# A change to a kernel

A Trainium2 kernel in Tile for eight cores. Each change is traced through the code before it is run; then its result is given, and at the end why.

## The inputs

From the reference program:

~~~python
D_MODEL = 1024
BATCH = 1
SEQ = 4096
DEPTH = 1
CHUNK = 64
N_LEFT_CHUNKS = 8
BAND = (N_LEFT_CHUNKS + 1) * CHUNK
MIX_WIDTH = D_MODEL
ATTN_WIDTH = MIX_WIDTH // 2
HEAD_DIM = 64
N_HEADS = ATTN_WIDTH // HEAD_DIM
REL_CLIP = 256
POOL_WIDTH = MIX_WIDTH - ATTN_WIDTH
POOL_WINDOWS = (2, 4, 8, 16)
N_POOL_GROUPS = len(POOL_WINDOWS)
POOL_GROUP = POOL_WIDTH // N_POOL_GROUPS
IN_WIDTH = 3 * ATTN_WIDTH + POOL_WIDTH + MIX_WIDTH
EPS = 1e-6
NEG_INF = -1e30
kernel_name = "hybrid_chunk_attn_pool_block"
_drawn_inputs = setup_float32
def setup_float32(seed: int = 0) -> dict:
    key = jax.random.key(0)
    ks = jax.random.split(key, 12)
    f32 = jnp.float32
    x = jax.random.normal(ks[0], (BATCH, SEQ, D_MODEL), f32)
    c = jax.random.normal(ks[1], (BATCH, D_MODEL), f32)
    norm_g = 1.0 + 0.02 * jax.random.normal(ks[2], (DEPTH, D_MODEL), f32)
    w_ada = 0.5 * D_MODEL ** -0.5 * jax.random.normal(ks[3], (DEPTH, D_MODEL, 3 * D_MODEL), f32)
    b_ada = 0.02 * jax.random.normal(ks[4], (DEPTH, 3 * D_MODEL), f32)
    w_in = D_MODEL ** -0.5 * jax.random.normal(ks[5], (DEPTH, D_MODEL, IN_WIDTH), f32)
    q_norm_g = 1.0 + 0.02 * jax.random.normal(ks[6], (DEPTH, HEAD_DIM), f32)
    k_norm_g = 1.0 + 0.02 * jax.random.normal(ks[7], (DEPTH, HEAD_DIM), f32)
    rel_bias = 0.5 * jax.random.normal(ks[8], (DEPTH, N_HEADS, 2 * REL_CLIP + 1), f32)
    w_pool = POOL_GROUP ** -0.5 * jax.random.normal(ks[9], (DEPTH, N_POOL_GROUPS, POOL_GROUP, POOL_GROUP), f32)
    pool_scale = 1.0 + 0.02 * jax.random.normal(ks[10], (DEPTH, POOL_WIDTH), f32)
    w_out = MIX_WIDTH ** -0.5 * jax.random.normal(ks[11], (DEPTH, MIX_WIDTH, D_MODEL), f32)
    return {"x": x, "c": c, "norm_g": norm_g, "w_ada": w_ada, "b_ada": b_ada,
            "w_in": w_in, "q_norm_g": q_norm_g, "k_norm_g": k_norm_g,
            "rel_bias": rel_bias, "w_pool": w_pool, "pool_scale": pool_scale,
            "w_out": w_out}
def setup_float32(seed=0):
    import zlib
    import numpy as np
    out = dict(_drawn_inputs(seed))
    spreads = {}
    factors = {'norm_g': 7.117,
     'b_ada': 3.612,
     'q_norm_g': 8.0,
     'k_norm_g': 8.0,
     'rel_bias': 6.399,
     'pool_scale': 8.0}
    for name, (base, spread) in spreads.items():
        noise = np.random.default_rng([zlib.crc32(name.encode()), seed]).standard_normal(out[name].shape)
        drawn = base * np.exp(spread * noise) if base else spread * noise
        out[name] = __import__('jax').numpy.asarray(drawn.astype(out[name].dtype))
    for name, factor in factors.items():
        out[name] = (out[name] * factor).astype(out[name].dtype)
    return out
def setup_inputs():
    return {k: jnp.asarray(v).astype(jnp.bfloat16) for k, v in setup_float32(0).items()}
~~~

## The kernel

This version passes the check below.

~~~python
import ml_dtypes
import numpy as np
import concourse.bass as bass
from concourse import mybir
from concourse.libnrt import (
    PhysicalAddress,
    get_dma_mask_from_physical,
    logical_to_physical_core_id,
)
from concourse.masks import make_identity
BF = mybir.dt.bfloat16
F32 = mybir.dt.float32
ACT = mybir.ActivationFunctionType
ALU = mybir.AluOpType
AX = mybir.AxisListType
POOL = mybir.EngineType.Pool
SP = mybir.EngineType.SP
N_ARMS = 512
WINDOWS = (2, 4, 8, 16)
EPS = 1e-6
MASKED = -1e30
def input_shard_spec():
    every = ("core_a", "core_b", "hbm")
    return {
        "x": (None, every, None),
        "w_ada": (None, None, every),
        "b_ada": (None, every),
    }
def _band_tables():
    s = np.arange(128)[:, None]
    t = np.arange(128)[None, :]
    t16 = np.arange(16)[None, :]
    body = np.zeros((128, 4, 128), np.float32)
    first = np.zeros((128, 4, 128), np.float32)
    prev = np.zeros((128, 4, 16), np.float32)
    for g, w in enumerate(WINDOWS):
        inside = (s <= t) & (s > t - w)
        body[:, g] = inside / w - (s == t)
        first[:, g] = inside / np.minimum(t + 1, w) - (s == t)
        prev[:, g] = ((s - 128) > (t16 - w)) / w
    flat = lambda a: a.reshape(128, -1)
    ordinary = np.concatenate([flat(body), flat(prev), np.zeros((128, 2))], axis=1)
    rank0 = np.concatenate(
        [flat(first), flat(prev) * 0, np.full((128, 2), MASKED)], axis=1
    )
    per_rank = np.stack([rank0] + [ordinary] * 7)
    return per_rank.astype(ml_dtypes.bfloat16), ordinary.astype(ml_dtypes.bfloat16)
def _targets(arm):
    rank = arm.logical % 8
    base = arm.logical - rank
    phys = [
        logical_to_physical_core_id(base + r, arm.node_id_4 & 1, trn_type="TRN2")
        for r in range(8)
    ]
    return rank, phys
def _engines(phys, src, dst):
    return get_dma_mask_from_physical(phys[src], phys[dst])
def kernel(tc, ins, outs):
    nc = tc.nc
    out = outs[0]
    x, w_in, w_out = ins["x"], ins["w_in"], ins["w_out"]
    per_rank_np, ordinary_np = _band_tables()
    per_rank_tab = nc.inline_tensor(per_rank_np, name="band_first")
    ordinary_tab = nc.inline_tensor(ordinary_np, name="band_rest")
    ext_dram = nc.dram_tensor("bias_ext", [8, 768], BF)
    recv = [nc.dram_tensor(f"recv{i}", [8, 128, 1024], BF) for i in range(4)]
    arm_phys = [logical_to_physical_core_id(r, 0, trn_type="TRN2") for r in range(8)]
    into0 = sum(bin(_engines(arm_phys, r, 0)).count("1") for r in range(1, 8))
    from contextlib import ExitStack
    with ExitStack() as es:
        cst = es.enter_context(tc.tile_pool(name="cst", bufs=1))
        big = es.enter_context(tc.tile_pool(name="big", bufs=1))
        wk = es.enter_context(tc.tile_pool(name="wk", bufs=2))
        sm = es.enter_context(tc.tile_pool(name="sm", bufs=4))
        att = es.enter_context(tc.tile_pool(name="att", bufs=3))
        psS = es.enter_context(tc.psum_pool(name="psS", bufs=2))
        psA = es.enter_context(tc.psum_pool(name="psA", bufs=2))
        psT = es.enter_context(tc.psum_pool(name="psT", bufs=2))
        def trt(shape, dt):
            return psT.tile(shape, dt, name="tr", tag="tr")
        def acct(shape, dt=F32):
            return psA.tile(shape, dt, name="acc", tag="acc")
        def st():
            return psS.tile([128, 1024], F32, name="S", tag="S")
        ident = cst.tile([128, 128], BF, name="ident")
        flip = cst.tile([128, 128], BF, name="flip")
        stage = cst.tile([64, 128], BF, name="stage")
        cols = cst.tile([128, 32], F32, name="cols")
        colsb = cst.tile([128, 8], BF, name="colsb")
        wada = cst.tile([128, 8, 384], BF, name="wada")
        bada = cst.tile([1, 384], BF, name="bada")
        modrow = cst.tile([1, 384], F32, name="modrow")
        every = cst.tile([1, 8, 384], F32, name="every")
        ones_f = cst.tile([1, 128], F32, name="ones_f")
        eps_t = cst.tile([128, 1], F32, name="eps_t")
        modc = cst.tile([128, 16], F32, name="modc")
        G = cst.tile([128, 8], F32, name="G")
        qg = cst.tile([128, 1], F32, name="qg")
        gate_b = cst.tile([128, 1024], F32, name="gate_b")
        bandF = cst.tile([128, 578], BF, name="bandF")
        bandR = cst.tile([128, 578], BF, name="bandR")
        ext = cst.tile([8, 768], BF, name="ext")
        rb = cst.tile([8, 513], BF, name="rb")
        wpool = cst.tile([128, 4, 128], BF, name="wpool")
        xt = big.tile([128, 4, 1024], BF, name="xt")
        hT = big.tile([128, 8, 512], BF, name="hT")
        win = big.tile([128, 8, 3072], BF, name="win")
        wout = big.tile([128, 8, 1024], BF, name="wout")
        kvo = big.tile([128, 2, 4, 512], BF, name="kvo")
        kvh = big.tile([128, 2, 4, 512], BF, name="kvh")
        qz = big.tile([128, 4, 2, 512], BF, name="qz")
        szT = big.tile([128, 8, 512], BF, name="szT")
        u = big.tile([128, 4, 512], BF, name="u")
        uh = big.tile([128, 512], BF, name="uh")
        yT = big.tile([128, 8, 512], BF, name="yT")
        bias = big.tile([128, 8, 640], BF, name="bias")
        kTo, vo = kvo[:, 0], kvo[:, 1]
        kTh, vh = kvh[:, 0], kvh[:, 1]
        nc.scalar.dma_start(out=stage[0:8, :], in_=ins["c"][0].rearrange("(a p) -> a p", p=128))
        nc.sync.dma_start(out=wada[:, 0:4, :], in_=ins["w_ada"][0, 0:512].rearrange("(k p) c -> p k c", p=128))
        nc.sync.dma_start(out=wada[:, 4:8, :], in_=ins["w_ada"][0, 512:1024].rearrange("(k p) c -> p k c", p=128))
        nc.gpsimd.memset(uh[:], 0.0)
        make_identity(nc, ident[:])
        nc.gpsimd.memset(flip[:], 0.0)
        nc.gpsimd.affine_select(out=flip[:], in_=flip[:], compare_op=ALU.not_equal, fill=1.0, base=-127, pattern=[[1, 128]], channel_multiplier=1)
        nc.vector.memset(ones_f[:], 1.0)
        nc.vector.memset(eps_t[:], EPS)
        for i in range(4):
            nc.sync.dma_start(out=xt[:, i, :], in_=x[0, i * 128:(i + 1) * 128, :])
        nc.scalar.dma_start(out=stage[8:16, :], in_=ins["norm_g"][0].rearrange("(a p) -> a p", p=128))
        nc.scalar.dma_start(out=stage[16:20, :], in_=ins["pool_scale"][0].rearrange("(a p) -> a p", p=128))
        nc.gpsimd.dma_start(out=bada[:], in_=ins["b_ada"][:, :])
        for half in range(2):
            nc.gpsimd.dma_start(out=stage[20:21, half * 64:(half + 1) * 64], in_=ins["q_norm_g"][:, :])
            nc.gpsimd.dma_start(out=stage[21:22, half * 64:(half + 1) * 64], in_=ins["k_norm_g"][:, :])
        def load_win(c0, n):
            nc.sync.dma_start(
                out=win[:, :, c0:c0 + n],
                in_=w_in[0, :, c0:c0 + n].rearrange("(k p) c -> p k c", p=128),
            )
        load_win(512, 512)
        load_win(1024, 512)
        load_win(0, 512)
        load_win(1536, 512)
        load_win(2048, 512)
        load_win(2560, 512)
        nc.scalar.dma_start(out=rb[:], in_=ins["rel_bias"][0])
        nc.sync.dma_start(out=wout[:], in_=w_out[0].rearrange("(k p) c -> p k c", p=128))
        nc.scalar.dma_start(out=wpool[:], in_=ins["w_pool"][0].rearrange("g i o -> i g o"))
        pid = nc.sync.partition_id()
        nc.sync.dma_start(out=bandF[:], in_=per_rank_tab[bass.ds(pid, 1), :, :].rearrange("a p c -> (a p) c"))
        nc.sync.dma_start(out=bandR[:], in_=ordinary_tab[:, :])
        nc.gpsimd.tensor_copy(out=ext[:, 0:383], in_=rb[:, 0:1].to_broadcast([8, 383]))
        nc.gpsimd.tensor_copy(out=ext[:, 383:767], in_=rb[:, 0:384])
        nc.gpsimd.memset(ext[:, 767:768], 0.0)
        nc.scalar.dma_start(out=ext_dram[:, :], in_=ext[:])
        nc.scalar.dma_start(out=bias[:], in_=bass.AP(ext_dram, 0, [[1, 128], [768, 8], [1, 640]]))
        nc.gpsimd.memset(bias[64:128, :, 576:640], MASKED)
        nc.gpsimd.memset(bias[0:64, :, 0:64], MASKED)
        shared = [every[:], kvh[:], uh[:]] + [r[:, :, :] for r in recv]
        cc = es.enter_context(
            tc.collective(replica_groups=[list(range(8))], shared_outs=shared, sems=6)
        )
        s_mod, s_halo = cc.sems[0], cc.sems[1]
        s_out = cc.sems[2:6]
        nc.gpsimd.memset(qz[64:128, :, 0, :], 0.0)
        nc.gpsimd.memset(qz[0:64, :, 1, :], 0.0)
        pc = trt([128, 1024], BF)
        nc.tensor.transpose(pc[:, 0:22], stage[0:22, :], ident[0:22, 0:22])
        nc.vector.tensor_copy(out=cols[:, 0:22], in_=pc[:, 0:22])
        nc.vector.tensor_copy(out=colsb[:], in_=pc[:, 0:8])
        nc.vector.scalar_tensor_tensor(out=qg[:], in0=cols[:, 20:21], scalar=0.125, in1=cols[:, 21:22], op0=ALU.mult, op1=ALU.mult)
        pm = acct([128, 512])
        for k in range(8):
            nc.tensor.matmul(pm[0:1, 0:384], lhsT=colsb[:, k:k + 1], rhs=wada[:, k, :], start=k == 0, stop=k == 7)
        nc.vector.tensor_tensor(out=modrow[:], in0=pm[0:1, 0:384], in1=bada[:], op=ALU.add)
        inc = cc.remote_dma_broadcast_einops(every[:], modrow[:], remote_sem=s_mod, repeat="R p f -> S p R f")
        cc.wait_inc(s_mod, inc, acquire=[every[:]])
        flat = every[:].rearrange("p r f -> p (r f)")
        pmc = trt([128, 512], F32)
        for b in range(16):
            nc.tensor.matmul(pmc[:, b:b + 1], lhsT=flat[:, b * 128:(b + 1) * 128], rhs=ones_f[:, 0:1], start=True, stop=True)
        nc.vector.tensor_copy(out=modc[:], in_=pmc[:, 0:16])
        nc.vector.scalar_tensor_tensor(out=G[:], in0=modc[:, 8:16], scalar=1.0, in1=cols[:, 8:16], op0=ALU.add, op1=ALU.mult)
        xn = []
        for i in range(4):
            junk = wk.tile([128, 1024], BF, name="junk", tag="jk")
            ss = sm.tile([128, 1], F32, name="ss")
            nc.scalar.activation(out=junk[:], in_=xt[:, i, :], func=ACT.Square, accum_out=ss[:])
            sd = sm.tile([128, 1], F32, name="sd")
            nc.scalar.activation(out=sd[:], in_=ss[:], func=ACT.Sqrt, scale=1.0 / 1024, bias=eps_t[:])
            rs = sm.tile([128, 1], F32, name="rs")
            nc.vector.reciprocal(out=rs[:], in_=sd[:])
            xi = wk.tile([128, 1024], BF, name="xn", tag="xo", bufs=4)
            nc.vector.tensor_scalar(out=xi[:], in0=xt[:, i, :], scalar1=rs[:], scalar2=None, op0=ALU.mult)
            xn.append(xi)
        for k in range(8):
            tp = trt([128, 1024], BF)
            for i in range(4):
                nc.tensor.transpose(tp[:, i * 128:(i + 1) * 128], xn[i][:, k * 128:(k + 1) * 128], ident[:])
            if k % 2 == 0:
                nc.vector.tensor_scalar(out=hT[:, k, :], in0=tp[:, 0:512], scalar1=G[:, k:k + 1], scalar2=modc[:, k:k + 1], op0=ALU.mult, op1=ALU.add)
            else:
                nc.scalar.activation(out=hT[:, k, :], in_=tp[:, 0:512], func=ACT.Identity, scale=G[:, k:k + 1], bias=modc[:, k:k + 1])
        for h in range(2):
            pg = acct([128, 512])
            nc.tensor.matmul(pg[:], lhsT=ones_f[:], rhs=flat[:, 2048 + h * 512:2048 + (h + 1) * 512], start=True, stop=True)
            nc.scalar.copy(out=gate_b[:, h * 512:(h + 1) * 512], in_=pg[:])
        for m in range(8):
            nc.gpsimd.tensor_tensor(out=wout[:, m, :], in0=wout[:, m, :], in1=gate_b[:], op=ALU.mult)
        def proj_rows(ps, i, c0):
            for k in range(8):
                nc.tensor.matmul(ps, lhsT=hT[:, k, i * 128:(i + 1) * 128], rhs=win[:, k, c0:c0 + 512], start=k == 0, stop=k == 7)
        def rows_to_cols(n, reverse):
            if not reverse:
                tp = trt([128, 1024], BF)
                for m in range(4):
                    nc.tensor.transpose(tp[:, m * 128:(m + 1) * 128], n[:, m * 128:(m + 1) * 128], ident[:])
                return tp
            tp = trt([128, 512], F32)
            for m in range(4):
                nc.tensor.matmul(tp[:, m * 128:(m + 1) * 128], lhsT=n[:, m * 128:(m + 1) * 128], rhs=flip[:], start=True, stop=True)
            return tp
        def head_norm(ps, reverse=False):
            sq = wk.tile([128, 512], F32, name="sq", tag="jk")
            nc.scalar.activation(out=sq[:], in_=ps, func=ACT.Square)
            ss = sm.tile([128, 8], F32, name="hss")
            nc.vector.tensor_reduce(out=ss[:], in_=sq[:].rearrange("p (h d) -> p h d", d=64), axis=AX.X, op=ALU.add)
            sd = sm.tile([128, 8], F32, name="hsd")
            nc.scalar.activation(out=sd[:], in_=ss[:], func=ACT.Sqrt, scale=1.0 / 64, bias=eps_t[:])
            rs = sm.tile([128, 8], F32, name="hrs")
            nc.vector.reciprocal(out=rs[:], in_=sd[:])
            n = wk.tile([128, 512], BF, name="hn")
            nc.vector.tensor_tensor(
                out=n[:].rearrange("p (h d) -> p h d", d=64),
                in0=ps.rearrange("p (h d) -> p h d", d=64),
                in1=rs[:].unsqueeze(2).to_broadcast([128, 8, 64]),
                op=ALU.mult,
            )
            return rows_to_cols(n, reverse)
        for i in range(4):
            s = st()
            proj_rows(s[:, 0:512], i, 512)
            proj_rows(s[:, 512:1024], i, 1024)
            tp = head_norm(s[:, 0:512])
            nc.vector.tensor_copy(out=kTo[:, :, i * 128:(i + 1) * 128], in_=tp[:, 0:512].rearrange("p (m t) -> p m t", m=4))
            nc.scalar.copy(out=vo[:, i, :], in_=s[:, 512:1024])
        for i in (3, 2, 1, 0):
            s = st()
            proj_rows(s[:, 0:512], i, 1536)
            proj_rows(s[:, 512:1024], i, 0)
            nc.scalar.copy(out=u[:, i, :], in_=s[:, 0:512])
            if i == 3:
                for arm in tc.SwitchCoreId([POOL], n=N_ARMS):
                    rank, phys = _targets(arm)
                    dst = (rank + 1) % 8
                    mask = _engines(phys, rank, dst)
                    one = mask & -mask
                    pa = PhysicalAddress.from_phys(phys[dst])
                    rid, pnc = arm.pa.rid, pa.pnc
                    cc.remote_dma_fused([
                        bass.RemoteDMATransfer(
                            dma_engine_mask=mask ^ one, srcs=[kvo[:]],
                            dsts=[bass.Dst(kvh[:], rid=rid, pnc=pnc, write_sem=s_halo.sem)]),
                        bass.RemoteDMATransfer(
                            dma_engine_mask=one, srcs=[u[112:128, 3, :]],
                            dsts=[bass.Dst(uh[112:128, :], rid=rid, pnc=pnc, write_sem=s_halo.sem)]),
                    ])
                    src = (rank - 1) % 8
                    cc.wait_inc(s_halo, bin(_engines(phys, src, rank)).count("1"), acquire=[kvh[:], uh[:]])
            tp = head_norm(s[:, 512:1024], reverse=True)
            for hh in range(2):
                nc.vector.tensor_scalar(
                    out=qz[hh * 64:(hh + 1) * 64, :, hh, i * 128:(i + 1) * 128],
                    in0=tp[hh * 64:(hh + 1) * 64, 0:512].rearrange("p (m t) -> p m t", m=4),
                    scalar1=qg[hh * 64:(hh + 1) * 64, :], scalar2=None, op0=ALU.mult)
        for i in range(4):
            s = st()
            for half in range(2):
                c0 = 2048 + (2 * i + half) * 128
                for k in range(8):
                    nc.tensor.matmul(s[:, half * 512:(half + 1) * 512], lhsT=win[:, k, c0:c0 + 128], rhs=hT[:, k, :], start=k == 0, stop=k == 7)
            nc.scalar.activation(out=szT[:, 2 * i:2 * i + 2, :], in_=s[:].rearrange("p (a t) -> p a t", a=2), func=ACT.Silu)
        for g in range(4):
            mp = acct([128, 512])
            ch = slice(g * 128, (g + 1) * 128)
            for i in (3, 2, 1, 0):
                band = bandF if i == 0 else bandR
                before = uh[:, ch] if i == 0 else u[:, i - 1, ch]
                nc.tensor.matmul(mp[:, i * 128:(i + 1) * 128], lhsT=u[:, i, ch], rhs=band[:, g * 128:(g + 1) * 128], start=True, stop=False)
                nc.tensor.matmul(mp[:, i * 128:i * 128 + 16], lhsT=before, rhs=band[:, 512 + g * 16:512 + (g + 1) * 16], start=False, stop=True)
            mix = wk.tile([128, 512], BF, name="mix")
            nc.scalar.copy(out=mix[:], in_=mp[:])
            yp = acct([128, 512])
            nc.tensor.matmul(yp[:], lhsT=wpool[:, g, :], rhs=mix[:], start=True, stop=True)
            nc.vector.scalar_tensor_tensor(out=yT[:, 4 + g, :], in0=yp[:], scalar=cols[:, 16 + g:17 + g], in1=szT[:, 4 + g, :], op0=ALU.mult, op1=ALU.mult)
        order = (3, 2, 1, 0)
        for n_done, i in enumerate(order):
            t_new = 3 - i
            nc.vector.tensor_scalar(
                out=bias[:, :, t_new * 128:(t_new + 1) * 128], in0=bias[:, :, t_new * 128:(t_new + 1) * 128],
                scalar1=bandF[:, 576:577], scalar2=None, op0=ALU.add)
            pv = acct([128, 512])
            negm = sm.tile([128, 8], F32, name="negm")
            rsum = sm.tile([128, 8], F32, name="rsum")
            tok = slice(i * 128, (i + 1) * 128)
            nh = (4 - i) * 128
            for h in range(8):
                m, hh = divmod(h, 2)
                s = st()
                nc.tensor.matmul(s[:, 512 - nh:512], lhsT=qz[:, m, hh, tok], rhs=kTh[:, m, i * 128:512], start=True, stop=True)
                nc.tensor.matmul(s[:, 512:512 + (i + 1) * 128], lhsT=qz[:, m, hh, tok], rhs=kTo[:, m, 0:(i + 1) * 128], start=True, stop=True)
                win_s = s[:, i * 128:i * 128 + 640]
                sp = att.tile([128, 640], F32, name="sp")
                nc.vector.tensor_tensor_reduce(
                    out=sp[:], in0=win_s, in1=bias[:, h, :], scale=-1.0, scalar=3.0e38,
                    op0=ALU.add, op1=ALU.min, accum_out=negm[:, h:h + 1])
                p = att.tile([128, 640], BF, name="p")
                nc.scalar.activation(out=p[:], in_=sp[:], func=ACT.Exp, scale=-1.0, bias=negm[:, h:h + 1], accum_out=rsum[:, h:h + 1])
                tp = trt([128, 1024], BF)
                for t in range(5):
                    nc.tensor.transpose(tp[:, t * 128:(t + 1) * 128], p[:, t * 128:(t + 1) * 128], ident[:])
                pt = att.tile([128, 640], BF, name="pt")
                if h % 4 == 3:
                    nc.scalar.copy(out=pt[:], in_=tp[:, 0:640])
                else:
                    nc.vector.tensor_copy(out=pt[:], in_=tp[:, 0:640])
                for t in range(5):
                    w = i + t
                    v = vh[:, w, h * 64:(h + 1) * 64] if w < 4 else vo[:, w - 4, h * 64:(h + 1) * 64]
                    nc.tensor.matmul(pv[:, h * 64:(h + 1) * 64], lhsT=pt[:, t * 128:(t + 1) * 128], rhs=v, start=t == 0, stop=t == 4)
            rinv = sm.tile([128, 8], F32, name="rinv")
            nc.vector.reciprocal(out=rinv[:], in_=rsum[:])
            a = wk.tile([128, 512], BF, name="a")
            nc.vector.tensor_tensor(
                out=a[:].rearrange("p (h d) -> p h d", d=64), in0=pv[:].rearrange("p (h d) -> p h d", d=64),
                in1=rinv[:].unsqueeze(2).to_broadcast([128, 8, 64]), op=ALU.mult)
            tp = rows_to_cols(a, reverse=True)
            nc.vector.tensor_tensor(out=yT[:, 0:4, tok], in0=tp[:].rearrange("p (m t) -> p m t", m=4), in1=szT[:, 0:4, tok], op=ALU.mult)
            o = wk.tile([128, 1024], BF, name="o", tag="xo", bufs=4)
            for half in range(2):
                po = acct([128, 512])
                for m in range(8):
                    nc.tensor.matmul(po[:], lhsT=yT[:, m, tok], rhs=wout[:, m, half * 512:(half + 1) * 512], start=m == 0, stop=m == 7)
                nc.vector.tensor_tensor(out=o[:, half * 512:(half + 1) * 512], in0=po[:], in1=xt[:, i, half * 512:(half + 1) * 512], op=ALU.add)
            def collect(j):
                cc.wait_inc(s_out[j], into0, acquire=[recv[j][:, :, :]])
                nc.sync.dma_start(
                    out=out[0].rearrange("(r j p) d -> r j p d", r=8, j=4)[1:8, j],
                    in_=recv[j][1:8, :, :])
            for arm in tc.SwitchCoreId([POOL, SP], n=N_ARMS):
                rank, phys = _targets(arm)
                if rank == 0:
                    nc.sync.dma_start(out=out[0, i * 128:(i + 1) * 128, :], in_=o[:])
                    if n_done > 0:
                        collect(order[n_done - 1])
                    if n_done == 3:
                        collect(i)
                else:
                    pa = PhysicalAddress.from_phys(phys[0])
                    cc.remote_dma(recv[i][rank], o[:], remote_sem=s_out[i], pid=pa.pnc, routing_id=arm.pa.rid, dma_engine_mask=_engines(phys, rank, 0))
~~~

## The check

Each version is built for the chip and then run in the instruction-level simulator with its race detector on. The run must end, and the outputs must be finite and agree with the reference within bounds. A version can fail by a data race, a semaphore race, a deadlock, NaN or inf, wrong values, a read of memory that it has not written, or a refusal by the build. The simulator fills memory that was never written with NaN and refuses most reads of bytes that still belong to an earlier tile. Tile gives a tile its slot at its first write; tiles of one tag take their slots in the order in which the code first writes them, while other ready work may be reordered; a deadlock over slots is found when the kernel is built. The race detector takes semaphore waits and drains, with what follows from them, as order. Queue order serves between TensorE's matmuls and transposes, except in the row-tile case below; on another engine it does not order a compute instruction's write after an earlier compute instruction's read, whatever the distance. It also counts as data races, when nothing orders them, two engines on one PSUM bank and 32-partition quadrant, reads included; two matmuls from different row tiles of one tiling mode into one bank and quadrant; and two Pool instructions in which different Q7 cores both read or both write the same 16 partitions, the cores being counted from each operand's start partition. A wait on an engine's compute instruction covers its earlier compute instructions. Most reads of SBUF or PSUM bytes last written under another tensor's name are refused, padding included.

## Change 1, to the kernel above

~~~diff
--- before.py
+++ after.py
@@ -62,6 +62,7 @@
     per_rank_np, ordinary_np = _band_tables()
     per_rank_tab = nc.inline_tensor(per_rank_np, name="band_first")
     ordinary_tab = nc.inline_tensor(ordinary_np, name="band_rest")
+    gate_dram = nc.dram_tensor("gate_row", [8, 128], F32)
     ext_dram = nc.dram_tensor("bias_ext", [8, 768], BF)
     recv = [nc.dram_tensor(f"recv{i}", [8, 128, 1024], BF) for i in range(4)]
     arm_phys = [logical_to_physical_core_id(r, 0, trn_type="TRN2") for r in range(8)]
@@ -78,20 +79,24 @@
         psT = es.enter_context(tc.psum_pool(name="psT", bufs=2))
         def trt(shape, dt):
             return psT.tile(shape, dt, name="tr", tag="tr")
-        def acct(shape, dt=F32):
-            return psA.tile(shape, dt, name="acc", tag="acc")
+        def acct():
+            return psA.tile([128, 512], F32, name="acc", tag="acc")
         def st():
             return psS.tile([128, 1024], F32, name="S", tag="S")
         ident = cst.tile([128, 128], BF, name="ident")
+        ident_f = cst.tile([24, 24], F32, name="ident_f")
         flip = cst.tile([128, 128], BF, name="flip")
-        stage = cst.tile([64, 128], BF, name="stage")
-        cols = cst.tile([128, 32], F32, name="cols")
-        colsb = cst.tile([128, 8], BF, name="colsb")
+        warm = cst.tile([128, 512], BF, name="warm")
+        c_rows = cst.tile([8, 128], BF, name="c_rows")
+        g_rows = cst.tile([8, 128], BF, name="g_rows")
+        stage = cst.tile([8, 128], BF, name="stage")
+        cz = cst.tile([128, 8, 9], BF, name="cz")
+        gcol = cst.tile([128, 8], F32, name="gcol")
+        cols = cst.tile([128, 8], F32, name="cols")
         wada = cst.tile([128, 8, 384], BF, name="wada")
-        bada = cst.tile([1, 384], BF, name="bada")
-        modrow = cst.tile([1, 384], F32, name="modrow")
-        every = cst.tile([1, 8, 384], F32, name="every")
-        ones_f = cst.tile([1, 128], F32, name="ones_f")
+        bada = cst.tile([3, 128], BF, name="bada")
+        modrow = cst.tile([3, 128], F32, name="modrow")
+        every = cst.tile([24, 128], F32, name="every")
         eps_t = cst.tile([128, 1], F32, name="eps_t")
         modc = cst.tile([128, 16], F32, name="modc")
         G = cst.tile([128, 8], F32, name="G")
@@ -116,73 +121,56 @@
         bias = big.tile([128, 8, 640], BF, name="bias")
         kTo, vo = kvo[:, 0], kvo[:, 1]
         kTh, vh = kvh[:, 0], kvh[:, 1]
-        nc.scalar.dma_start(out=stage[0:8, :], in_=ins["c"][0].rearrange("(a p) -> a p", p=128))
-        nc.sync.dma_start(out=wada[:, 0:4, :], in_=ins["w_ada"][0, 0:512].rearrange("(k p) c -> p k c", p=128))
-        nc.sync.dma_start(out=wada[:, 4:8, :], in_=ins["w_ada"][0, 512:1024].rearrange("(k p) c -> p k c", p=128))
-        nc.gpsimd.memset(uh[:], 0.0)
-        make_identity(nc, ident[:])
-        nc.gpsimd.memset(flip[:], 0.0)
-        nc.gpsimd.affine_select(out=flip[:], in_=flip[:], compare_op=ALU.not_equal, fill=1.0, base=-127, pattern=[[1, 128]], channel_multiplier=1)
-        nc.vector.memset(ones_f[:], 1.0)
-        nc.vector.memset(eps_t[:], EPS)
+        nc.scalar.dma_start(out=c_rows[:], in_=ins["c"][0].rearrange("(a p) -> a p", p=128))
+        nc.scalar.dma_start(out=bada[:], in_=ins["b_ada"][0].rearrange("(a p) -> a p", p=128))
+        nc.scalar.dma_start(out=g_rows[:], in_=ins["norm_g"][0].rearrange("(a p) -> a p", p=128))
+        for half in range(2):
+            nc.sync.dma_start(out=wada[:, half * 4:half * 4 + 4, :], in_=ins["w_ada"][0, half * 512:half * 512 + 512].rearrange("(k p) c -> p k c", p=128))
         for i in range(4):
             nc.sync.dma_start(out=xt[:, i, :], in_=x[0, i * 128:(i + 1) * 128, :])
-        nc.scalar.dma_start(out=stage[8:16, :], in_=ins["norm_g"][0].rearrange("(a p) -> a p", p=128))
-        nc.scalar.dma_start(out=stage[16:20, :], in_=ins["pool_scale"][0].rearrange("(a p) -> a p", p=128))
-        nc.gpsimd.dma_start(out=bada[:], in_=ins["b_ada"][:, :])
-        for half in range(2):
-            nc.gpsimd.dma_start(out=stage[20:21, half * 64:(half + 1) * 64], in_=ins["q_norm_g"][:, :])
-            nc.gpsimd.dma_start(out=stage[21:22, half * 64:(half + 1) * 64], in_=ins["k_norm_g"][:, :])
-        def load_win(c0, n):
-            nc.sync.dma_start(
-                out=win[:, :, c0:c0 + n],
-                in_=w_in[0, :, c0:c0 + n].rearrange("(k p) c -> p k c", p=128),
-            )
-        load_win(512, 512)
-        load_win(1024, 512)
-        load_win(0, 512)
-        load_win(1536, 512)
-        load_win(2048, 512)
-        load_win(2560, 512)
-        nc.scalar.dma_start(out=rb[:], in_=ins["rel_bias"][0])
-        nc.sync.dma_start(out=wout[:], in_=w_out[0].rearrange("(k p) c -> p k c", p=128))
-        nc.scalar.dma_start(out=wpool[:], in_=ins["w_pool"][0].rearrange("g i o -> i g o"))
-        pid = nc.sync.partition_id()
-        nc.sync.dma_start(out=bandF[:], in_=per_rank_tab[bass.ds(pid, 1), :, :].rearrange("a p c -> (a p) c"))
-        nc.sync.dma_start(out=bandR[:], in_=ordinary_tab[:, :])
-        nc.gpsimd.tensor_copy(out=ext[:, 0:383], in_=rb[:, 0:1].to_broadcast([8, 383]))
-        nc.gpsimd.tensor_copy(out=ext[:, 383:767], in_=rb[:, 0:384])
-        nc.gpsimd.memset(ext[:, 767:768], 0.0)
-        nc.scalar.dma_start(out=ext_dram[:, :], in_=ext[:])
-        nc.scalar.dma_start(out=bias[:], in_=bass.AP(ext_dram, 0, [[1, 128], [768, 8], [1, 640]]))
-        nc.gpsimd.memset(bias[64:128, :, 576:640], MASKED)
-        nc.gpsimd.memset(bias[0:64, :, 0:64], MASKED)
+        def load_win(c0, parts):
+            n = 8 // parts
+            for k in range(0, 8, n):
+                nc.sync.dma_start(
+                    out=win[:, k:k + n, c0:c0 + 512],
+                    in_=w_in[0, k * 128:(k + n) * 128, c0:c0 + 512].rearrange("(k p) c -> p k c", p=128),
+                )
+        load_win(512, 4)
+        load_win(1024, 4)
+        load_win(0, 2)
+        load_win(1536, 2)
+        nc.vector.memset(warm[:], 0.0)
+        nc.vector.memset(cz[:], 0.0)
+        nc.vector.memset(uh[:], 0.0)
+        nc.vector.memset(eps_t[:], EPS)
+        warm_act = sm.tile([128, 1], F32, name="ss")
+        nc.scalar.activation(out=warm_act[:], in_=eps_t[:], func=ACT.Sqrt)
+        make_identity(nc, ident[:])
+        nc.gpsimd.memset(ident_f[:], 0.0)
+        make_identity(nc, ident_f[:], nomemset=True)
         shared = [every[:], kvh[:], uh[:]] + [r[:, :, :] for r in recv]
         cc = es.enter_context(
-            tc.collective(replica_groups=[list(range(8))], shared_outs=shared, sems=6)
+            tc.collective(replica_groups=[list(range(8))], shared_outs=shared, sems=8)
         )
-        s_mod, s_halo = cc.sems[0], cc.sems[1]
-        s_out = cc.sems[2:6]
-        nc.gpsimd.memset(qz[64:128, :, 0, :], 0.0)
-        nc.gpsimd.memset(qz[0:64, :, 1, :], 0.0)
+        s_mod, s_kv, s_u = cc.sems[0], cc.sems[1], cc.sems[2]
+        s_out = cc.sems[3:8]
+        def spin(n):
+            w = trt([128, 512], F32)
+            for _ in range(n):
+                nc.tensor.matmul(w[:], lhsT=warm[:, 0:128], rhs=warm[:], start=True, stop=True)
+        spin(8)
         pc = trt([128, 1024], BF)
-        nc.tensor.transpose(pc[:, 0:22], stage[0:22, :], ident[0:22, 0:22])
-        nc.vector.tensor_copy(out=cols[:, 0:22], in_=pc[:, 0:22])
-        nc.vector.tensor_copy(out=colsb[:], in_=pc[:, 0:8])
-        nc.vector.scalar_tensor_tensor(out=qg[:], in0=cols[:, 20:21], scalar=0.125, in1=cols[:, 21:22], op0=ALU.mult, op1=ALU.mult)
-        pm = acct([128, 512])
+        nc.tensor.transpose(pc[:, 0:8], c_rows[:], ident[0:8, 0:8])
+        for j in range(3):
+            nc.vector.tensor_copy(out=cz[:, :, 4 * j], in_=pc[:, 0:8])
+        pm = acct()
         for k in range(8):
-            nc.tensor.matmul(pm[0:1, 0:384], lhsT=colsb[:, k:k + 1], rhs=wada[:, k, :], start=k == 0, stop=k == 7)
-        nc.vector.tensor_tensor(out=modrow[:], in0=pm[0:1, 0:384], in1=bada[:], op=ALU.add)
-        inc = cc.remote_dma_broadcast_einops(every[:], modrow[:], remote_sem=s_mod, repeat="R p f -> S p R f")
+            for j in range(3):
+                nc.tensor.matmul(pm[0:3, 0:128], lhsT=cz[:, k, 3 * j:3 * j + 3], rhs=wada[:, k, j * 128:(j + 1) * 128], start=k == 0 and j == 0, stop=k == 7 and j == 2)
+        nc.vector.tensor_tensor(out=modrow[:], in0=pm[0:3, 0:128], in1=bada[:], op=ALU.add)
+        inc = cc.remote_dma_broadcast_einops(every[:], modrow[:], remote_sem=s_mod, repeat="R p f -> S (R p) f")
         cc.wait_inc(s_mod, inc, acquire=[every[:]])
-        flat = every[:].rearrange("p r f -> p (r f)")
-        pmc = trt([128, 512], F32)
-        for b in range(16):
-            nc.tensor.matmul(pmc[:, b:b + 1], lhsT=flat[:, b * 128:(b + 1) * 128], rhs=ones_f[:, 0:1], start=True, stop=True)
-        nc.vector.tensor_copy(out=modc[:], in_=pmc[:, 0:16])
-        nc.vector.scalar_tensor_tensor(out=G[:], in0=modc[:, 8:16], scalar=1.0, in1=cols[:, 8:16], op0=ALU.add, op1=ALU.mult)
-        xn = []
+        xT = [psS.tile([128, 4, 512], BF, name="S", tag="S") for _ in range(2)]
         for i in range(4):
             junk = wk.tile([128, 1024], BF, name="junk", tag="jk")
             ss = sm.tile([128, 1], F32, name="ss")
@@ -193,21 +181,51 @@
             nc.vector.reciprocal(out=rs[:], in_=sd[:])
             xi = wk.tile([128, 1024], BF, name="xn", tag="xo", bufs=4)
             nc.vector.tensor_scalar(out=xi[:], in0=xt[:, i, :], scalar1=rs[:], scalar2=None, op0=ALU.mult)
-            xn.append(xi)
+            for k in range(8):
+                nc.tensor.transpose(xT[k // 4][:, k % 4, i * 128:(i + 1) * 128], xi[:, k * 128:(k + 1) * 128], ident[:])
+        pg = trt([128, 1024], BF)
+        nc.tensor.transpose(pg[:, 0:8], g_rows[:], ident[0:8, 0:8])
+        nc.vector.tensor_copy(out=gcol[:], in_=pg[:, 0:8])
+        pmc = trt([128, 512], F32)
+        nc.tensor.transpose(pmc[:, 0:24], every[:], ident_f[:])
+        nc.vector.scalar_tensor_tensor(out=G[:], in0=pmc[:, 8:16], scalar=1.0, in1=gcol[:], op0=ALU.add, op1=ALU.mult)
+        nc.vector.tensor_copy(out=modc[:], in_=pmc[:, 0:16])
         for k in range(8):
-            tp = trt([128, 1024], BF)
-            for i in range(4):
-                nc.tensor.transpose(tp[:, i * 128:(i + 1) * 128], xn[i][:, k * 128:(k + 1) * 128], ident[:])
-            if k % 2 == 0:
-                nc.vector.tensor_scalar(out=hT[:, k, :], in0=tp[:, 0:512], scalar1=G[:, k:k + 1], scalar2=modc[:, k:k + 1], op0=ALU.mult, op1=ALU.add)
+            src = xT[k // 4][:, k % 4, :]
+            if k in (1, 4, 7):
+                nc.scalar.activation(out=hT[:, k, :], in_=src, func=ACT.Identity, scale=G[:, k:k + 1], bias=modc[:, k:k + 1])
             else:
-                nc.scalar.activation(out=hT[:, k, :], in_=tp[:, 0:512], func=ACT.Identity, scale=G[:, k:k + 1], bias=modc[:, k:k + 1])
-        for h in range(2):
-            pg = acct([128, 512])
-            nc.tensor.matmul(pg[:], lhsT=ones_f[:], rhs=flat[:, 2048 + h * 512:2048 + (h + 1) * 512], start=True, stop=True)
-            nc.scalar.copy(out=gate_b[:, h * 512:(h + 1) * 512], in_=pg[:])
-        for m in range(8):
-            nc.gpsimd.tensor_tensor(out=wout[:, m, :], in0=wout[:, m, :], in1=gate_b[:], op=ALU.mult)
+                nc.vector.tensor_scalar(out=hT[:, k, :], in0=src, scalar1=G[:, k:k + 1], scalar2=modc[:, k:k + 1], op0=ALU.mult, op1=ALU.add)
+        load_win(2048, 1)
+        load_win(2560, 1)
+        nc.sync.dma_start(out=wout[:], in_=w_out[0].rearrange("(k p) c -> p k c", p=128))
+        nc.gpsimd.dma_start(out=gate_dram[:, :], in_=every[16:24, :])
+        nc.gpsimd.dma_start(out=gate_b[:], in_=bass.AP(gate_dram, 0, [[0, 128], [1, 1024]]))
+        nc.gpsimd.dma_start(out=rb[:], in_=ins["rel_bias"][0])
+        nc.gpsimd.dma_start(out=stage[0:4, :], in_=ins["pool_scale"][0].rearrange("(a p) -> a p", p=128))
+        for half in range(2):
+            nc.gpsimd.dma_start(out=stage[4:5, half * 64:(half + 1) * 64], in_=ins["q_norm_g"][:, :])
+            nc.gpsimd.dma_start(out=stage[5:6, half * 64:(half + 1) * 64], in_=ins["k_norm_g"][:, :])
+        nc.gpsimd.memset(flip[:], 0.0)
+        nc.gpsimd.affine_select(out=flip[:], in_=flip[:], compare_op=ALU.not_equal, fill=1.0, base=-127, pattern=[[1, 128]], channel_multiplier=1)
+        nc.gpsimd.memset(qz[64:128, :, 0, :], 0.0)
+        nc.gpsimd.memset(qz[0:64, :, 1, :], 0.0)
+        nc.gpsimd.dma_start(out=wpool[:], in_=ins["w_pool"][0].rearrange("g i o -> i g o"))
+        nc.gpsimd.dma_start(out=bandR[:], in_=ordinary_tab[:, :])
+        pid = nc.gpsimd.partition_id()
+        nc.gpsimd.dma_start(out=bandF[:], in_=per_rank_tab[bass.ds(pid, 1), :, :].rearrange("a p c -> (a p) c"))
+        nc.gpsimd.tensor_copy(out=ext[:, 0:383], in_=rb[:, 0:1].to_broadcast([8, 383]))
+        nc.gpsimd.tensor_copy(out=ext[:, 383:767], in_=rb[:, 0:384])
+        nc.gpsimd.memset(ext[:, 767:768], 0.0)
+        nc.gpsimd.dma_start(out=ext_dram[:, :], in_=ext[:])
+        nc.gpsimd.dma_start(out=bias[:], in_=bass.AP(ext_dram, 0, [[1, 128], [768, 8], [1, 640]]))
+        nc.gpsimd.memset(bias[64:128, :, 576:640], MASKED)
+        nc.gpsimd.memset(bias[0:64, :, 0:64], MASKED)
+        nc.gpsimd.tensor_scalar(out=gate_b[:], in0=gate_b[:], scalar1=0.5, scalar2=None, op0=ALU.mult)
+        pcol = trt([128, 1024], BF)
+        nc.tensor.transpose(pcol[:, 0:6], stage[0:6, :], ident[0:6, 0:6])
+        nc.vector.tensor_copy(out=cols[:, 0:6], in_=pcol[:, 0:6])
+        nc.vector.scalar_tensor_tensor(out=qg[:], in0=cols[:, 4:5], scalar=0.125, in1=cols[:, 5:6], op0=ALU.mult, op1=ALU.mult)
         def proj_rows(ps, i, c0):
             for k in range(8):
                 nc.tensor.matmul(ps, lhsT=hT[:, k, i * 128:(i + 1) * 128], rhs=win[:, k, c0:c0 + 512], start=k == 0, stop=k == 7)
@@ -238,51 +256,56 @@
                 op=ALU.mult,
             )
             return rows_to_cols(n, reverse)
-        for i in range(4):
-            s = st()
-            proj_rows(s[:, 0:512], i, 512)
-            proj_rows(s[:, 512:1024], i, 1024)
-            tp = head_norm(s[:, 0:512])
+        def do_k(ps, i):
+            proj_rows(ps, i, 512)
+            tp = head_norm(ps)
             nc.vector.tensor_copy(out=kTo[:, :, i * 128:(i + 1) * 128], in_=tp[:, 0:512].rearrange("p (m t) -> p m t", m=4))
-            nc.scalar.copy(out=vo[:, i, :], in_=s[:, 512:1024])
-        for i in (3, 2, 1, 0):
-            s = st()
-            proj_rows(s[:, 0:512], i, 1536)
-            proj_rows(s[:, 512:1024], i, 0)
-            nc.scalar.copy(out=u[:, i, :], in_=s[:, 0:512])
-            if i == 3:
-                for arm in tc.SwitchCoreId([POOL], n=N_ARMS):
-                    rank, phys = _targets(arm)
-                    dst = (rank + 1) % 8
-                    mask = _engines(phys, rank, dst)
-                    one = mask & -mask
-                    pa = PhysicalAddress.from_phys(phys[dst])
-                    rid, pnc = arm.pa.rid, pa.pnc
-                    cc.remote_dma_fused([
-                        bass.RemoteDMATransfer(
-                            dma_engine_mask=mask ^ one, srcs=[kvo[:]],
-                            dsts=[bass.Dst(kvh[:], rid=rid, pnc=pnc, write_sem=s_halo.sem)]),
-                        bass.RemoteDMATransfer(
-                            dma_engine_mask=one, srcs=[u[112:128, 3, :]],
-                            dsts=[bass.Dst(uh[112:128, :], rid=rid, pnc=pnc, write_sem=s_halo.sem)]),
-                    ])
-                    src = (rank - 1) % 8
-                    cc.wait_inc(s_halo, bin(_engines(phys, src, rank)).count("1"), acquire=[kvh[:], uh[:]])
-            tp = head_norm(s[:, 512:1024], reverse=True)
+        def do_q(ps, i):
+            proj_rows(ps, i, 0)
+            tp = head_norm(ps, reverse=True)
             for hh in range(2):
                 nc.vector.tensor_scalar(
                     out=qz[hh * 64:(hh + 1) * 64, :, hh, i * 128:(i + 1) * 128],
                     in0=tp[hh * 64:(hh + 1) * 64, 0:512].rearrange("p (m t) -> p m t", m=4),
                     scalar1=qg[hh * 64:(hh + 1) * 64, :], scalar2=None, op0=ALU.mult)
-        for i in range(4):
+        for i in range(2):
+            do_k(acct()[:], i)
+        s = st()
+        for i in (2, 3):
+            do_k(s[:, (i - 2) * 512:(i - 1) * 512], i)
+        for a in range(2):
             s = st()
-            for half in range(2):
-                c0 = 2048 + (2 * i + half) * 128
-                for k in range(8):
-                    nc.tensor.matmul(s[:, half * 512:(half + 1) * 512], lhsT=win[:, k, c0:c0 + 128], rhs=hT[:, k, :], start=k == 0, stop=k == 7)
-            nc.scalar.activation(out=szT[:, 2 * i:2 * i + 2, :], in_=s[:].rearrange("p (a t) -> p a t", a=2), func=ACT.Silu)
-        for g in range(4):
-            mp = acct([128, 512])
+            for b in range(2):
+                proj_rows(s[:, b * 512:(b + 1) * 512], 2 * a + b, 1024)
+                nc.scalar.copy(out=vo[:, 2 * a + b, :], in_=s[:, b * 512:(b + 1) * 512])
+        def send_next(srcs, dst, sem):
+            for arm in tc.SwitchCoreId([POOL], n=N_ARMS):
+                rank, phys = _targets(arm)
+                to, frm = (rank + 1) % 8, (rank - 1) % 8
+                pa = PhysicalAddress.from_phys(phys[to])
+                cc.remote_dma_fused([bass.RemoteDMATransfer(
+                    dma_engine_mask=_engines(phys, rank, to), srcs=[srcs],
+                    dsts=[bass.Dst(dst, rid=arm.pa.rid, pnc=pa.pnc, write_sem=sem.sem)])])
+                cc.wait_inc(sem, bin(_engines(phys, frm, rank)).count("1"), acquire=[dst])
+        send_next(kvo[:], kvh[:], s_kv)
+        for a in ((3, 2), (1, 0)):
+            s = st()
+            for n, i in enumerate(a):
+                do_q(s[:, n * 512:(n + 1) * 512], i)
+        def do_u(i):
+            ps = acct()
+            proj_rows(ps[:], i, 1536)
+            nc.scalar.copy(out=u[:, i, :], in_=ps[:])
+        def do_z(g):
+            ps = acct()
+            c0 = 2048 + g * 128
+            for k in range(8):
+                nc.tensor.matmul(ps[:], lhsT=win[:, k, c0:c0 + 128], rhs=hT[:, k, :], start=k == 0, stop=k == 7)
+            t = wk.tile([128, 512], F32, name="t", tag="jk")
+            nc.scalar.activation(out=t[:], in_=ps[:], func=ACT.Tanh, scale=0.5)
+            nc.vector.scalar_tensor_tensor(out=szT[:, g, :], in0=t[:], scalar=1.0, in1=ps[:], op0=ALU.add, op1=ALU.mult)
+        def do_pool(g):
+            mp = acct()
             ch = slice(g * 128, (g + 1) * 128)
             for i in (3, 2, 1, 0):
                 band = bandF if i == 0 else bandR
@@ -291,20 +314,56 @@
                 nc.tensor.matmul(mp[:, i * 128:i * 128 + 16], lhsT=before, rhs=band[:, 512 + g * 16:512 + (g + 1) * 16], start=False, stop=True)
             mix = wk.tile([128, 512], BF, name="mix")
             nc.scalar.copy(out=mix[:], in_=mp[:])
-            yp = acct([128, 512])
+            yp = acct()
             nc.tensor.matmul(yp[:], lhsT=wpool[:, g, :], rhs=mix[:], start=True, stop=True)
-            nc.vector.scalar_tensor_tensor(out=yT[:, 4 + g, :], in0=yp[:], scalar=cols[:, 16 + g:17 + g], in1=szT[:, 4 + g, :], op0=ALU.mult, op1=ALU.mult)
-        order = (3, 2, 1, 0)
-        for n_done, i in enumerate(order):
+            nc.vector.scalar_tensor_tensor(out=yT[:, 4 + g, :], in0=yp[:], scalar=cols[:, g:g + 1], in1=szT[:, 4 + g, :], op0=ALU.mult, op1=ALU.mult)
+        do_u(3)
+        send_next(u[112:128, 3, :], uh[112:128, :], s_u)
+        for m in range(8):
+            nc.gpsimd.tensor_tensor(out=wout[:, m, :], in0=wout[:, m, :], in1=gate_b[:], op=ALU.mult)
+        o_tiles = {}
+        def do_out(i, half, last=False):
+            tok = slice(i * 128, (i + 1) * 128)
+            if half == 0:
+                o_tiles[i] = wk.tile([128, 1024], BF, name="o", tag="xo", bufs=4)
+            o = o_tiles[i]
+            cs = slice(half * 512, (half + 1) * 512)
+            po = acct()
+            for m in (4, 5, 6, 7, 0, 1, 2, 3):
+                nc.tensor.matmul(po[:], lhsT=yT[:, m, tok], rhs=wout[:, m, cs], start=m == 4, stop=m == 3)
+            nc.vector.tensor_tensor(out=o[:, cs], in0=po[:], in1=xt[:, i, cs], op=ALU.add)
+            if half == 0 and not last:
+                return
+            piece = cs if last else slice(0, 1024)
+            sem = s_out[(i if half else 4) if last else i]
+            for arm in tc.SwitchCoreId([POOL, SP], n=N_ARMS):
+                rank, phys = _targets(arm)
+                if rank == 0:
+                    nc.sync.dma_start(out=out[0, tok, piece], in_=o[:, piece])
+                    cc.wait_inc(sem, into0, acquire=[recv[i][:, :, piece]])
+                    nc.sync.dma_start(
+                        out=out[0].rearrange("(r j p) d -> r j p d", r=8, j=4)[1:8, i, :, piece],
+                        in_=recv[i][1:8, :, piece])
+                else:
+                    pa = PhysicalAddress.from_phys(phys[0])
+                    cc.remote_dma(recv[i][rank][:, piece], o[:, piece], remote_sem=sem, pid=pa.pnc, routing_id=arm.pa.rid, dma_engine_mask=_engines(phys, rank, 0))
+        fill = {
+            3: [lambda i=i: do_u(i) for i in (2, 1, 0)] + [lambda g=g: do_z(g) for g in (0, 1, 2, 3)],
+            2: [lambda g=g: do_z(g) for g in (4, 5, 6, 7)] + [lambda g=g: do_pool(g) for g in range(4)],
+            1: [lambda h=h: do_out(3, h) for h in range(2)] + [lambda h=h: do_out(2, h) for h in range(2)],
+            0: [lambda h=h: do_out(1, h) for h in range(2)],
+        }
+        for i in (3, 2, 1, 0):
             t_new = 3 - i
             nc.vector.tensor_scalar(
                 out=bias[:, :, t_new * 128:(t_new + 1) * 128], in0=bias[:, :, t_new * 128:(t_new + 1) * 128],
                 scalar1=bandF[:, 576:577], scalar2=None, op0=ALU.add)
-            pv = acct([128, 512])
+            pv = acct()
             negm = sm.tile([128, 8], F32, name="negm")
             rsum = sm.tile([128, 8], F32, name="rsum")
             tok = slice(i * 128, (i + 1) * 128)
             nh = (4 - i) * 128
+            todo = list(fill[i])
             for h in range(8):
                 m, hh = divmod(h, 2)
                 s = st()
@@ -321,7 +380,7 @@
                 for t in range(5):
                     nc.tensor.transpose(tp[:, t * 128:(t + 1) * 128], p[:, t * 128:(t + 1) * 128], ident[:])
                 pt = att.tile([128, 640], BF, name="pt")
-                if h % 4 == 3:
+                if h % 2 == 1:
                     nc.scalar.copy(out=pt[:], in_=tp[:, 0:640])
                 else:
                     nc.vector.tensor_copy(out=pt[:], in_=tp[:, 0:640])
@@ -329,6 +388,9 @@
                     w = i + t
                     v = vh[:, w, h * 64:(h + 1) * 64] if w < 4 else vo[:, w - 4, h * 64:(h + 1) * 64]
                     nc.tensor.matmul(pv[:, h * 64:(h + 1) * 64], lhsT=pt[:, t * 128:(t + 1) * 128], rhs=v, start=t == 0, stop=t == 4)
+                want = len(fill[i]) * (7 - h) // 8
+                while len(todo) > want:
+                    todo.pop(0)()
             rinv = sm.tile([128, 8], F32, name="rinv")
             nc.vector.reciprocal(out=rinv[:], in_=rsum[:])
             a = wk.tile([128, 512], BF, name="a")
@@ -337,25 +399,5 @@
                 in1=rinv[:].unsqueeze(2).to_broadcast([128, 8, 64]), op=ALU.mult)
             tp = rows_to_cols(a, reverse=True)
             nc.vector.tensor_tensor(out=yT[:, 0:4, tok], in0=tp[:].rearrange("p (m t) -> p m t", m=4), in1=szT[:, 0:4, tok], op=ALU.mult)
-            o = wk.tile([128, 1024], BF, name="o", tag="xo", bufs=4)
-            for half in range(2):
-                po = acct([128, 512])
-                for m in range(8):
-                    nc.tensor.matmul(po[:], lhsT=yT[:, m, tok], rhs=wout[:, m, half * 512:(half + 1) * 512], start=m == 0, stop=m == 7)
-                nc.vector.tensor_tensor(out=o[:, half * 512:(half + 1) * 512], in0=po[:], in1=xt[:, i, half * 512:(half + 1) * 512], op=ALU.add)
-            def collect(j):
-                cc.wait_inc(s_out[j], into0, acquire=[recv[j][:, :, :]])
-                nc.sync.dma_start(
-                    out=out[0].rearrange("(r j p) d -> r j p d", r=8, j=4)[1:8, j],
-                    in_=recv[j][1:8, :, :])
-            for arm in tc.SwitchCoreId([POOL, SP], n=N_ARMS):
-                rank, phys = _targets(arm)
-                if rank == 0:
-                    nc.sync.dma_start(out=out[0, i * 128:(i + 1) * 128, :], in_=o[:])
-                    if n_done > 0:
-                        collect(order[n_done - 1])
-                    if n_done == 3:
-                        collect(i)
-                else:
-                    pa = PhysicalAddress.from_phys(phys[0])
-                    cc.remote_dma(recv[i][rank], o[:], remote_sem=s_out[i], pid=pa.pnc, routing_id=arm.pa.rid, dma_engine_mask=_engines(phys, rank, 0))
+        for half in range(2):
+            do_out(0, half, last=True)
~~~

### Trace

1. The diff in order:
   - `gate_dram` is added, and `acct()` is fixed at [128,512] F32.
   - New constants are `ident_f`, `warm`, `c_rows`, `g_rows`, `cz`, `gcol`. `stage`, `cols`, `bada`, `modrow`, `every` are reshaped.
   - Loads are reordered. `uh` is cleared on Vector. `sems=8`.
   - `spin`, the new `pm` product, and `xT` in tag S.
   - `pmc` becomes a transpose, and `gate_b` comes by DMA.
   - The Pool block (flip, qz, ext, bias, gate_b) moves behind the collective.
   - `do_k`, `do_q`, two `send_next` calls, `do_u`, `do_z`, `do_pool`, `do_out`, `fill`.

2. Is the modulation still right? `cz[:, :, 4*j]` puts c at columns 0, 4, 8. `cz[:, k, 3*j:3*j+3]` is 0:3, 3:6, 6:9, so c stands at row j and the other two rows add zero. `start` is true once (k=0, j=0) and every product covers [3,128], so all 24 accumulate. `modrow` row j is block 3R+j, and "(R p)" places it at row 3R+p of `every`. The transpose gives `pmc` column b = block b: shift 0:8, scale 8:16, gate 16:24. The helper's handling of this layout is left out. The transpose is F32 in and out, with identity [24,24].

3. Written before read? `c_rows` and `g_rows` have 8 rows, each filled by one DMA. `stage` rows 0..5 are written and `stage[0:6]` is read. `cols` 0:4 hold pool_scale, 4 q, 5 k; the readers use `g:g+1`, `4:5`, `5:6`. `cz` and `warm` are cleared whole. `uh` is cleared whole and rows 112:128 then arrive remotely. `gate_dram` [8,128] is filled from `every[16:24]`, and the 1024 elements are read with partition step 0. Every byte has a writer.

4. PSUM slots. `xT` is 4*512*2 = 4096 bytes, the S size; the two tiles hold both S slots until hT is made, and the first `st()` write follows that. In attention, pv takes one acc slot at h=0 before any filler: for i=3, `7*7//8` = 6, so one filler is popped after h=0. do_pool holds mp until `mix`, and yp, which needs `mix`, then takes mp's slot. No wait cycle forms. At h=7 `want` is 0, so z(0..3) come before the i=3 product with `szT[:, 0:4]`. For i=2, z(4..7) come before pool(0..3). The four o tiles follow four xn tiles in xo with bufs=4.

5. The factor of two: `(tanh(z/2)+1)*z` is twice silu. It multiplies both halves of yT, and `gate_b` times 0.5 goes into wout. This cancels. `t` is SBUF and `ps` PSUM, so there is one PSUM tensor input.

6. Semaphores. `s_kv` and `s_u` each have one sender and wait for the popcount of that sender's mask. Rows 3, 2, 1 use `s_out[3]`, `[2]`, `[1]`; row 0 uses `[4]` for half 0 and `[0]` for half 1. Each of the five is waited once at `into0`. Rank 0 now waits at once, but by then its halo sends are issued, so no other core waits on rank 0.

7. The Pool queue's neighbours changed. In the old code the instruction before the upper-half memset of qz was a memset of bias, also on halves. The memset `bias[64:128]` waited on the bias DMA, which waited on the ext DMA, which waited on Pool's ext memset. That chain covered the earlier `affine_select` on flip. Which waits stand there now?

8. New order: `nc.gpsimd.affine_select(out=flip[:], in_=flip[:], ...)`, then `nc.gpsimd.memset(qz[64:128, :, 0, :], 0.0)`. flip starts at partition 0, so cores 4..7 write partitions 64..127. qz starts at 64, so counted from the start partition cores 0..3 write 64..127. Partitions 64..79 are written by core 4 and then by core 0. The qz memset reads nothing, and qz is its slot's only user, so no data dependency makes it wait. The Trainium skill's GPSIMD page says consecutive Pool instructions are no barrier between Q7 cores: a core starts its next share when its own is done. Under the check's rule this pair is a race although the bytes differ. Could reordering save it? Flip and qz have no input to wait for, and no printed line puts a wait between them.

9. A second pair lies further down. `nc.gpsimd.memset(bias[64:128, :, 576:640], MASKED)` has cores 0..3 writing 64..127, and the memset `bias[0:64]` has the same cores on 0..63. Then `nc.gpsimd.tensor_scalar(out=gate_b[:], in0=gate_b[:], ...)` has cores 4..7 writing 64..127. Its only producer is the gate_b DMA, issued well before. That wait does not cover the bias memset. This pair is also unordered by anything printed.

10. Does the first qz memset conflict with what follows? The memset on `qz[0:64]` has cores 0..3 on partitions 0..63, like flip, which agrees. The ext copies use partitions 0..7 on core 0. The bias memsets match qz's cores. The wout products start at 0; they follow `send_next`, whose Pool waits are on remote semaphores, and gate_b's result, which is Pool work behind the memsets. So the two pairs in steps 8 and 9 are the places.

11. Remaining places: xT is read by ACT and DVE from one bank (k=0 and 1, k=4 and 5, k=6 and 7), which Tile's same-bank serialisation within a tensor orders. SBUF shrinks: `every` goes from 12288 to 512 bytes per partition, against 1024 for `warm`. `uh` cleared on Vector must precede the neighbour's write; how the collective's ready signal depends on it is left out.

12. Weighing: values, slots and semaphores hold. What stands out is Pool's removed bias chain: the full-width flip write and the upper-half qz write now lie side by side with different cores on 64..127, and bias against gate_b repeats it. Whether the builder adds a wait for such pairs is not printed; on the printed lines nothing orders them. The forecast is a data race, met first at flip against qz.

Verdict before the run: it fails with a data race (chance of passing: 42 in 100).

### Result

The version passed the check.

## Why change 1 passed

A near version failed with a data race:

~~~text
concourse.bass_interp.WorkerRaceCondition: Worker process crashed during simulation: 1 (exit code 1), 3 (exit code 1), 4 (exit code 1), 7 (exit code 1), 8 (exit code 1)
Worker 1 raised bass_rust.RaceCondition: Multi-core race on uh_151: prior op issued by core 0, current op issued by core 7 (detected on core 0)
WRITE(uh_151) without proper synchronization with prior op WRITE(uh_151) which is core 0 Pool instruction #20, but this WRITE is only synchronized with core 0 Pool instructions through #16.
Prior Instruction I-335 :  PL Memset out=[dt.bfloat16@uh_151_set:[[512, 128], [1, 512]]] mode=Const constant=0  layer=timed_kernel
[cut]
~~~

From that version to this one:

~~~diff
--- before.py
+++ after.py
@@ -142,4 +142,5 @@
         nc.vector.memset(warm[:], 0.0)
         nc.vector.memset(cz[:], 0.0)
+        nc.vector.memset(uh[:], 0.0)
         nc.vector.memset(eps_t[:], EPS)
         warm_act = sm.tile([128, 1], F32, name="ss")
@@ -210,5 +211,4 @@
         nc.gpsimd.memset(qz[64:128, :, 0, :], 0.0)
         nc.gpsimd.memset(qz[0:64, :, 1, :], 0.0)
-        nc.gpsimd.memset(uh[:], 0.0)
         nc.gpsimd.dma_start(out=wpool[:], in_=ins["w_pool"][0].rearrange("g i o -> i g o"))
         nc.gpsimd.dma_start(out=bandR[:], in_=ordinary_tab[:, :])
~~~

The deciding rule comes from the code and the message together: where the clear of a buffer covers bytes that peers write, the clear must be ordered before their write, as it is here by standing before the collective that shares the buffer is entered.

The place where the change could most easily have broken is `uh`. The pool products use all 128 rows of it for i=0, while the left neighbour sends only `uh[112:128, :]`, so the rest must be cleared and the clear must precede that remote write. Here `nc.vector.memset(uh[:], 0.0)` stands before `tc.collective(..., shared_outs=shared, sems=8)`, and `shared` lists `uh[:]`.

The near version instead had `nc.gpsimd.memset(uh[:], 0.0)` after the qz memsets, behind the collective. Its message names the pair: core 0's Pool Memset I-335, instruction #20, against a WRITE of `uh_151` issued by core 7, which is synchronized with core 0's Pool only through #16. Core 7's `to` is core 0, so the write is `send_next(u[112:128, 3, :], uh[112:128, :], s_u)`. The receiver's `cc.wait_inc` cannot help: it holds back only later accesses on the receiving core. The lines that differ move this clear ahead of the collective and from Pool to Vector; the engine is not what decides, since the first kernel clears `uh` on Pool ahead of its collective and passes.

The trace in hindsight. Steps 8 and 9 went wrong. They took flip against qz, and bias against gate_b, as unordered because no printed line shows a wait. Step 8 dismissed reordering because flip and qz have no input to wait for, and step 12 left open whether the builder adds a wait; the forecast then counted both as absent. Yet the kernel writes no waits for its other dependencies within a core either, so the absence of a printed wait could not carry the verdict. The pass shows no such race was reported; it names no wait, and on the chip the hazard between Q7 cores is real where nothing orders it.

Step 11 touched the real place, "`uh` cleared on Vector must precede the neighbour's write", and left it open. The printed order, clear, then `shared_outs=shared` containing `uh[:]`, then sends, would have closed it.

Step 6 is loose in "Rank 0 now waits at once, but by then its halo sends are issued": `cc.wait_inc` by default executes nothing and holds no engine; here it is the `nc.sync.dma_start` behind it, which reads the acquired `recv` pieces, that waits. Step 10 is loose too in "`send_next`, whose Pool waits are on remote semaphores": the `cc.wait_inc` calls there execute nothing themselves.

Step 1 is false in saying that qz and gate_b move behind the collective: in the old code the qz memsets and the writes of `gate_b` already stood after `tc.collective`.

To carry over. When a change moves the clear of a buffer listed in `shared_outs`, check that the clear still stands before the collective is entered, since a receiver's later wait does not order a peer's write after it.
